# A change to a kernel

A Trainium2 kernel in raw Bass. Each change is traced through the code before it is run; then its result is given, and at the end why.

## The inputs

From the reference program:

~~~python
D_MODEL = 1024
BATCH = 1
SEQ = 256
DEPTH = 1
HEAD_DIM = 64
S5_CH = D_MODEL // 4
S5_GROUP = 16
S5_NGROUPS = S5_CH // S5_GROUP
S5_STATE = 64
S5_DT_MIN = 1e-3
S5_DT_MAX = 1e-1
MOBA_HEADS = D_MODEL // 128
MOBA_W = MOBA_HEADS * HEAD_DIM
MOBA_BLOCK = 256
MOBA_TOPK = 3
MOBA_QCHUNK = 32
ROPE_THETA = 500000.0
ROPE_DIMS = HEAD_DIM // 4
RET_HEADS = D_MODEL // 256
RET_W = RET_HEADS * HEAD_DIM
RET_CHUNK = 128
RET_ANGLE_BASE = 10000.0
MIX_W = S5_CH + MOBA_W + RET_W
SPLIT_SIZES = (S5_CH, MOBA_W, MOBA_W, MOBA_W, RET_W, RET_W, RET_W, RET_W)
IN_W = sum(SPLIT_SIZES)
SPLIT_POINTS = tuple(sum(SPLIT_SIZES[:i + 1]) for i in range(len(SPLIT_SIZES) - 1))
PEER_KEYS = 128
PEER_EXPERTS = PEER_KEYS * PEER_KEYS
PEER_HEADS = 8
PEER_TOPK = 16
PEER_QDIM = 128
PEER_CHUNK = 128
EPS = 1e-6
kernel_name = 'hymba_s5_moba_retnet_peer'
_drawn_inputs = setup_inputs
def setup_inputs(seed: int = 0) -> dict:
    key = jax.random.key(seed)
    ks = jax.random.split(key, 24)
    L, D, f32 = DEPTH, D_MODEL, jnp.float32
    nrm = lambda k, shp, sc: jax.random.normal(k, shp, f32) * sc
    gain = lambda k, n: 1.0 + 0.02 * jax.random.normal(k, (L, n), f32)
    return {
        'x': jax.random.normal(ks[0], (BATCH, SEQ, D), f32),
        'norm1_g': gain(ks[1], D),
        'w_in': nrm(ks[2], (L, D, IN_W), D ** -0.5),
        's5_lam_re': -0.5 + nrm(ks[3], (L, S5_NGROUPS, S5_STATE), 0.01),
        's5_lam_im': math.pi * jnp.arange(S5_STATE, dtype=f32) + nrm(ks[4], (L, S5_NGROUPS, S5_STATE), 0.01),
        's5_log_dt': jax.random.uniform(ks[5], (L, S5_NGROUPS), f32, math.log(S5_DT_MIN), math.log(S5_DT_MAX)),
        's5_b_re': nrm(ks[6], (L, S5_NGROUPS, S5_STATE, S5_GROUP), (2 * S5_GROUP) ** -0.5),
        's5_b_im': nrm(ks[7], (L, S5_NGROUPS, S5_STATE, S5_GROUP), (2 * S5_GROUP) ** -0.5),
        's5_c_re': nrm(ks[8], (L, S5_NGROUPS, S5_GROUP, S5_STATE), (2 * S5_STATE) ** -0.5),
        's5_c_im': nrm(ks[9], (L, S5_NGROUPS, S5_GROUP, S5_STATE), (2 * S5_STATE) ** -0.5),
        's5_d': nrm(ks[10], (L, S5_CH), 1.0),
        's5_w_glu': nrm(ks[11], (L, S5_CH, S5_CH), S5_CH ** -0.5),
        'moba_q_g': gain(ks[12], HEAD_DIM),
        'moba_k_g': gain(ks[13], HEAD_DIM),
        'mix_out_g': gain(ks[14], MIX_W),
        'w_out': nrm(ks[15], (L, MIX_W, D), 0.5 * MIX_W ** -0.5),
        'norm2_g': gain(ks[16], D),
        'peer_w_q': nrm(ks[17], (L, D, PEER_HEADS * PEER_QDIM), D ** -0.5),
        'peer_sub_keys': nrm(ks[18], (L, PEER_HEADS, 2, PEER_KEYS, PEER_QDIM // 2), (PEER_QDIM // 2) ** -0.5),
        'peer_u': nrm(ks[19], (L, PEER_EXPERTS, D), D ** -0.5),
        'peer_v': nrm(ks[20], (L, PEER_EXPERTS, D), D ** -0.5),
    }
def setup_inputs(seed=0):
    import zlib
    import numpy as np
    out = dict(_drawn_inputs(seed))
    spreads = {}
    factors = {'norm1_g': 3.977,
     's5_lam_re': 64.0,
     's5_lam_im': 28.024,
     's5_log_dt': 32.68,
     's5_b_re': 38.528,
     's5_b_im': 39.912,
     's5_c_re': 40.104,
     's5_c_im': 40.216,
     'moba_q_g': 8.0,
     'moba_k_g': 8.0,
     'mix_out_g': 6.727,
     'norm2_g': 8.0,
     'peer_w_q': 4.113,
     'peer_sub_keys': 4.102,
     'peer_u': 4.575,
     'peer_v': 4.104}
    for name, (base, spread) in spreads.items():
        noise = np.random.default_rng([zlib.crc32(name.encode()), seed]).standard_normal(out[name].shape)
        drawn = base * np.exp(spread * noise) if base else spread * noise
        out[name] = __import__('jax').numpy.asarray(drawn.astype(out[name].dtype))
    for name, factor in factors.items():
        out[name] = (out[name] * factor).astype(out[name].dtype)
    return out
~~~

## The kernel

This version passes the check below. Parts that the changes do not touch are left out, as marked.

~~~python
from contextlib import ExitStack
import numpy as np
import concourse.bass as bass
from concourse import mybir
F32 = mybir.dt.float32
F32R = mybir.dt.float32r
U32 = mybir.dt.uint32
ALU = mybir.AluOpType
ACT = mybir.ActivationFunctionType
AX = mybir.AxisListType
P = 128
S = 256
TT = S // P
D = 1024
KC = D // P
EPS = 1e-6
# ... lines 17 to 19 left out
S5_C = S5_CH // P
HD = 64
MH, MW = 8, 512
RH, RW = 4, 256
ROPE = HD // 4
SCALE = HD ** -0.5
MASKED = -1e30
NKEY = 128
EXPERTS = NKEY * NKEY
PH, PK = 8, 16
# ... lines 30 to 32 left out
FRONT = 5 * KC
TAIL = FRONT + 4 * KC
MIX_ORDER = (6, 7, 2, 3, 4, 5, 0, 1)
# ... lines 36 to 50 left out
ROUND = 1.5 * 2.0 ** 23
PI_LOW = 3.1415925
V_G1, V_G2, V_GM = 0, 8, 16
V_LR, V_LI, V_LDT = 24, 32, 40
V_D = 48
V_GQK = 50
# ... lines 57 to 67 stand in the diff
    return (1 + m // KC if m < FRONT else 6 + (m - FRONT) // KC), m % KC
class Chain:
    def __init__(self, eng, sem):
        self.eng, self.sem, self.n = eng, sem, 0
    def did(self, ins):
        self.n += 1
        ins.then_inc(self.sem, 1)
    def settle(self):
        self.eng.wait_ge(self.sem, self.n)
def build(nc, x, w_in, vecs, consts, rots, decay, mask, s5_b, s5_c, w_glu, w_out, w_q, keys, u_t, v, out, spill):
    with ExitStack() as ctx:
        def sb(name, shape, dt=F32):
            return ctx.enter_context(nc.sbuf_tensor(name, shape, dt))
        def sem(name):
            return ctx.enter_context(nc.semaphore(name))
# ... lines 83 to 99 left out
        ps = ctx.enter_context(nc.psum_tensor("ps", [P, 8, 512], F32))
# ... lines 101 to 117 left out
        qk = take(TT * 2 * MW).rearrange("p (t d) -> p t d", t=TT)
        mv = take(TT * MW).rearrange("p (t d) -> p t d", t=TT)
        ret = take(TT * 4 * RW).rearrange("p (t d) -> p t d", t=TT)
        uT = take(S5_C * S).rearrange("p (c t) -> p c t", c=S5_C)
        ymix = take(TT * D).rearrange("p (t d) -> p t d", t=TT)
        rot_tmp = ymix.rearrange("p t d -> p (t d)")
        r3 = lambda a, k: a.rearrange("p (k t) -> p k t", k=k)
        pc, pS, zb = (r3(take(S5_T * S), S5_T) for _ in range(3))
        squares = done_proj
        xr = xn.rearrange("p t d -> p (t d)").rearrange("p (j t) -> p j t", j=S5_T)
        att1 = take(MH * S).rearrange("p (g k) -> p g k", g=MH)
        att0 = ymix[:, :, S5_CH:S5_CH + MW].rearrange("p t (g k) -> p t g k", g=4)
# ... lines 130 to 136 left out
        tables = w_ring[1].rearrange("p k n -> p (k n)")
# ... lines 138 to 140 left out
        sc = take(TT * 2 * PH * NKEY).rearrange("p (t c h n) -> p t c h n", t=TT, c=2, h=PH)
        work = take(2 * PH * NKEY).rearrange("p (c h n) -> p c h n", c=2, h=PH)
        work2 = take(2 * PH * NKEY)
# ... lines 144 to 150 stand in the diff
        b_s = rawf[:, 2304:2304 + 512].rearrange("p (r j c) -> p r j c", r=2, j=S5_T)
        c_s = rawf[:, 2816:2816 + 512].rearrange("p (r j c) -> p r j c", r=2, j=S5_T)
        bb = rawf[:, 3328:3328 + 512].rearrange("p (r j c) -> p r j c", r=2, j=S5_T)
        c_neg = b_s
        silu_t = rawf[:, 3328:3328 + 512].rearrange("p (t d) -> p t d", t=TT)
# ... lines 156 to 163 left out
        params_in, s5_b_in, consts_in = sem("params_in"), sem("s5_b_in"), sem("consts_in")
# ... lines 165 to 172 left out
        turn_ready, phase_ready = sem("phase_turns_ready"), sem("phases_ready")
        bb_ready, bT_psum, bT_ready = sem("bb_ready"), sem("bT_in_psum"), sem("bT_ready")
        u_tok_ready, uT_psum, u_ready = sem("u_tok_ready"), sem("u_t_in_psum"), sem("u_ready")
        bu_psum = sem("bu_in_psum")
        proj_ready = sem("proj_ready")
# ... lines 178 to 184 stand in the diff
        ret_read, o_sq = sem("ret_scores_read"), sem("moba_out_squares")
        s_psum, s_read, max_ready, exp_ready = sem("scores_in_psum"), sem("scores_read"), sem("max_ready"), sem("exp_ready")
        pT_psum, pT_ready = sem("probs_t_in_psum"), sem("probs_t_ready")
# ... lines 188 to 208 left out
        V = nc.vector
        A = nc.scalar
        def cols(off, n):
            return vec[:, off:off + n]
# ... lines 213 to 221 left out
        dt, expo, mag, ang, kk, s1, c1, half = (tiny(8) for _ in range(8))
        ar, ai, den, fr, fi, q1, q2, q3 = (tiny(8) for _ in range(8))
        rest, power = tiny(8), tiny(8)
        phi, quarter, sums, qk_rstd = tiny(8), tiny(1), tiny(32), tiny(32)
        std = tiny(32)
        hmax, hsum = tiny(16), tiny(16)
# ... lines 228 to 246 left out
        def _(sp):
            sp.dma_start(vec[:], vecs).then_inc(params_in, 16)
            sp.dma_start(ident, consts[:, C_ID:C_ID + P]).then_inc(con_in, 16)
            for t in range(TT):
                sp.dma_start(xs[:, t, :], x[t * P:(t + 1) * P, :]).then_inc(x_in[t], 16)
            first = w_src[0].rearrange("(k p) n -> p k n", p=P)
            sp.dma_start(w_ring[0][:, 0:4, 0:S5_CH], first[:, 0:4]).then_inc(first_in, 16)
            sp.dma_start(times, consts[:, C_IOTA:C_N]).then_inc(times_in, 16)
            sp.dma_start(w_ring[0][:, 4:KC, 0:S5_CH], first[:, 4:KC]).then_inc(w_in_sem[0], 16)
# ... lines 256 to 262 stand in the diff
                    sp.dma_start(decay_s, decay).then_inc(consts_in, 16)
                    sp.wait_ge(u_psum, TT)
                elif 3 < n <= 8:
                    sp.wait_ge(lo_ready, KC * (n - W_SLOTS))
                elif n > 8:
                    sp.wait_ge(lo_ready, FRONT + KC * (n - W_SLOTS - 5))
                sp.dma_start(w_ring[n % W_SLOTS], w_src[n].rearrange("(k p) n -> p k n", p=P))\
                    .then_inc(w_in_sem[n % W_SLOTS], 16)
            def load_tile(weights, tile, s):
                sp.dma_start(raw[:, s, :], weights[tile]).then_inc(raw_in[s], 16)
            sp.wait_ge(ret_mix, 1)
            sp.wait_ge(moba_mix, 1)
            sp.wait_ge(s5_mix, 1)
            for s in range(UN):
                load_tile(u_t, s, s)
            sp.wait_ge(lo_ready, FRONT + 2 * KC)
            sp.dma_start(keys_s, keys).then_inc(keys_in, 16)
            def keys_turn(t, weights, nxt, store):
                for s in range(UN):
                    sp.wait_ge(lo_ready, TAIL + 8 * t + 2 * s + 2)
                    load_tile(weights, nxt + s, s)
                    if store and s % 2:
                        sp.wait_ge(act_ready, UN * t + s + 1)
# ... lines 286 to 290 left out
            for b in range(2):
                sp.wait_ge(spilled[b], 16 * (TURNS - 1))
            with sp.Fori(0, TURNS - 1) as t:
                for s in range(UN):
                    if s % 2:
                        sp.wait_ge(product_done, UN * t + s + 1)
                        sp.dma_start(acts[:, s - 1:s + 1, :].rearrange("p a t -> p (a t)"), spill[2 * t + s // 2])\
                            .then_inc(acts_in[s // 2], 16)
                    sp.wait_ge(v_lo_ready, 8 * t + 2 * s + 2)
                    load_tile(v, UN * t + s, s)
            for n in range(2 * TT):
                sp.wait_ge(sum_ready, n + 1)
# ... lines 303 to 307 left out
        def _(pe):
# ... lines 309 to 320 left out
            def drive(n):
                for r in range(2):
                    for jj in range(2):
                        j = 2 * (n % 2) + jj
                        mm = pe.matmul(ps[:, 6 + jj, r * S:(r + 1) * S], bT[32 * j:32 * j + 32, r * 2 + n // 2, :],
                                       uT[32 * j:32 * j + 32, n // 2, :], start=True, stop=True)
                mm.then_inc(bu_psum, 1)
# ... lines 328 to 349 left out
            def by_slices(n, ks):
                for k in ks:
                    m = KC * (n - 1) + k
                    if n == 1:
                        pe.wait_ge(th_ready, k + 1)
                        pe.wait_ge(tl_ready, k + 1)
                    if k == 0 and n == 2:
                        pe.wait_ge(turn_ready, 2)
                    if k == 0 and n >= 3:
                        pe.wait_ge(proj_ready, 2 * (n - 2))
                    pe.wait_ge(lo_ready, m + 1)
                    for t in range(TT):
                        r = slice(t * P, (t + 1) * P)
                        mm = halves_product(ps[:, 2 * ((n - 1) % 2) + t, :],
                                            [(h_hi[:, k, r], h_lo[:, k, r], w_hi[:, m % 4, :], w_lo[:, m % 4, :])],
                                            k == 0, k == KC - 1)
                    mm.then_inc(half_used, 1)
            def turn_heads(a):
                pe.wait_ge(rot_ready, a + 1)
# ... lines 369 to 375 left out
            def late_scores(i):
                if i:
                    pe.wait_ge(s_read, i)
                else:
                    pe.wait_ge(rotT_ready, 2)
                for h in (2 * i, 2 * i + 1):
                    for o_ in range(2):
                        r = slice(HD * o_, HD * (o_ + 1))
                        mm = pe.matmul(ps[:, 4 + o_, (h % 2) * S:(h % 2 + 1) * S], mqT[r, h, P:S], mkT[r, h, :],
                                       start=True, stop=True)
                mm.then_inc(s_psum, 1)
# ... lines 387 to 397 left out
            mm.then_inc(bT_psum, 1)
            by_slices(1, range(1, 3))
            pe.wait_ge(u_ready, 1)
# ... lines 401 to 429 stand in the diff
                for h in range(2):
                    for t in range(TT):
# ... lines 432 to 440 stand in the diff
                mm.then_inc(pT_psum, 1)
            pe.wait_ge(exp_ready, 8)
            pe.wait_ge(s_read, 3)
# ... lines 444 to 451 left out
            for h in range(2):
                for o_ in range(2):
                    r = slice(HD * o_, HD * (o_ + 1))
                    mm = pe.matmul(ps[:, 2 + o_, h * P:(h + 1) * P], rkT[r, h, P:S], rqT[r, h, P:S], start=True, stop=True)
            mm.then_inc(rs_psum, 1)
            pe.wait_ge(exp_ready, 16)
# ... lines 458 to 463 stand in the diff
                pe.matmul(ps[:, 2, h * HD:(h + 1) * HD], rP0[:, h, 0:P], ret[:, 0, vc], start=True, stop=True)
                o1 = ps[:, 2, RW + h * HD:RW + (h + 1) * HD]
                pe.matmul(o1, rP0[:, h, P:S], ret[:, 0, vc], start=True, stop=False)
                mm = pe.matmul(o1, rP1[:, h, :], ret[:, 1, vc], start=False, stop=True)
            mm.then_inc(ret_o_psum, 1)
            pe.wait_ge(ret_read, 1)
            for b in range(2):
                turn(b, [att1[:, 4 * b + h, P:S] for h in range(4)])
            pe.wait_ge(pT_ready, 4)
            for h in range(MH):
                g = 4 * (h % 2) + h // 2
# ... lines 475 to 489 stand in the diff
                c = slice(h * HD, (h + 1) * HD)
                pe.matmul(ps[:, 5, c], att1[:, g, 0:P], mv[:, 0, c], start=True, stop=False)
                mm = pe.matmul(ps[:, 5, c], att1[:, g, P:S], mv[:, 1, c], start=False, stop=True)
# ... lines 493 to 516 left out
            for n in range(2):
                for i, k in enumerate(MIX_ORDER):
# ... lines 519 to 524 left out
                    pe.wait_ge(lo_ready, FRONT + KC * n + i + 1)
# ... lines 526 to 595 left out
            def values_turn(t, first=False, last=False):
                for s in range(UN):
                    pe.wait_ge(w_ready, UN * t + s + 1)
                    for h in range(2):
                        pe.wait_ge(v_lo_ready, 8 * t + 2 * s + h + 1)
                        slot = 2 * (s % 2) + h
                        for tt_ in range(TT):
                            r = slice(tt_ * P, (tt_ + 1) * P)
                            mm = halves_product(ps[:, 4 + 2 * h + tt_, :],
                                                [(a_hi[:, s, r], a_lo[:, s, r], w_hi[:, slot, :], w_lo[:, slot, :])],
                                                first and s == 0, last and s == UN - 1)
                        mm.then_inc(half_used, 1)
            pe.wait_ge(group_done, S // GT)
            values_turn(0, first=True)
# ... lines 610 to 625 stand in the diff
            did, settle = ch.did, ch.settle
            n_var = [0]
            def step(ins):
                did(ins)
                settle()
            def tt(out_, a, b, op):
                return V.tensor_tensor(out_, a, b, op)
            def variance(sums_, at, n, scale, eps=EPS):
                V.tensor_scalar(std[:, at:at + n], sums_, scale, eps, ALU.mult, ALU.add).then_inc(var_ready, 1)
                n_var[0] += 1
                return n_var[0]
            def rstd_of(n_th, at, n, dst):
                dve.wait_ge(std_ready, n_th)
                return V.reciprocal(dst, std[:, at:at + n])
            V.memset(mv[:, 0, 0:P], 0.0).then_inc(zeros_ready, 1)
            V.memset(quarter, float(np.pi / 2)).then_inc(zeros_ready, 1)
            def transposed_low(gain, n, order=range(KC)):
                for i, k in enumerate(order):
                    dve.wait_ge(th_ready, n * KC + 2 * (i // 2) + 2)
                    V.scalar_tensor_tensor(h_lo[:, k, :], ps[:, k // 2, (k % 2) * S:(k % 2 + 1) * S], cols(gain + k, 1),
                                           h_hi[:, k, :].bitcast(F32), ALU.mult, ALU.subtract).then_inc(tl_ready, 1)
# ... lines 647 to 657 left out
            tt(expo, cols(V_LR, 8), dt, ALU.mult).then_inc(expo_ready, 1)
# ... lines 659 to 667 left out
            V.tensor_scalar(half, half, float(np.pi / 2), None, ALU.add).then_inc(ang_ready, 1)
# ... lines 669 to 675 left out
            x_var = variance(ss_x, 0, TT, 1.0 / D)
            for k in range(4, KC):
                dve.wait_ge(t_psum, k // 2 + 1)
# ... lines 679 to 696 stand in the diff
            did(tt(ar, mag, c1, ALU.mult))
            did(tt(ai, mag, s1, ALU.mult))
            settle()
            step(V.tensor_scalar(ar, ar, -1.0, None, ALU.add))
# ... lines 701 to 719 left out
            settle()
            did(tt(bb[:, 0], bb[:, 0], t_a, ALU.subtract))
# ... lines 722 to 765 stand in the diff
                dve.wait_ge(phase_ready, 2 * (n // 2) + 2)
                dve.wait_ge(bu_psum, n + 1)
                did(tt(drive_c, zr_p, pc[:, js], ALU.mult))
                did(tt(drive_s, zr_p, pS[:, js], ALU.mult))
                settle()
                did(tt(zr_p, zi_p, pS[:, js], ALU.mult))
                settle()
                did(tt(zi_p, zi_p, pc[:, js], ALU.mult))
                settle()
                did(tt(zr_p, zr_p, drive_c, ALU.add))
                did(tt(zi_p, zi_p, drive_s, ALU.subtract))
                settle()
                for jj in range(2):
                    for z in (zr_p, zi_p):
                        did(V.tensor_tensor_scan(z[:, jj], mag[:, 2 * n + jj:2 * n + jj + 1].to_broadcast([P, S]), z[:, jj],
                                                 0.0, ALU.mult, ALU.add))
                settle()
                did(tt(xr[:, js], zi_p, pc[:, js], ALU.mult))
                did(tt(zb[:, js], zi_p, pS[:, js], ALU.mult))
                settle()
                did(tt(pc[:, js], zr_p, pc[:, js], ALU.mult))
                tt(pS[:, js], zr_p, pS[:, js], ALU.mult).then_inc(states_ready, 1)
                dve.wait_ge(states_ready, n + 1)
                settle()
            def late_scores(i):
                dve.wait_ge(s_psum, i + 1)
                for o_ in range(2):
                    g = 4 * o_ + 2 * i
                    ins = V.scalar_tensor_tensor(att1[:, g:g + 2], ps[:, 4 + o_, :].rearrange("p (h k) -> p h k", h=2), SCALE,
                                                 mask_s.unsqueeze(1).to_broadcast([P, 2, S]), ALU.mult, ALU.add)
                    if o_:
                        ins.then_inc(s_read, 1)
                    else:
                        did(ins)
                settle()
# ... lines 801 to 820 stand in the diff
                                             mask_s[:, P:S].unsqueeze(1).to_broadcast([P, 4, P]), ALU.mult, ALU.add)
                if b:
                    ins.then_inc(s_read, 1)
                else:
# ... lines 825 to 833 stand in the diff
            did(V.scalar_tensor_tensor(g_c, silu_t, 1.0, g_c, ALU.add, ALU.mult))
            dve.wait_ge(rs_psum, 1)
            dec = decay_s.rearrange("p (h o) i -> p h o i", o=2)
            for o_ in range(2):
                ins = tt(rP0.rearrange("p (h o) i -> p h o i", o=2)[:, :, o_],
                         ps[:, o_, :].rearrange("p (h i) -> p h i", h=2), dec[:, :, o_], ALU.mult)
                if o_:
                    ins.then_inc(ret_read, 1)
            for o_ in range(2):
                ins = tt(rP1.rearrange("p (h o) i -> p h o i", o=2)[:, :, o_],
                         ps[:, 2 + o_, 0:256].rearrange("p (h i) -> p h i", h=2), dec[:, :, o_, 0:P], ALU.mult)
                if o_:
                    ins.then_inc(rp_ready, 1)
            dve.wait_ge(y_psum, 1)
            for c in range(S5_C):
                V.scalar_tensor_tensor(uT[:, c, :], uT[:, c, :], cols(V_D + c, 1), ps[:, 6, c * S:(c + 1) * S],
                                       ALU.mult, ALU.add).then_inc(y_lin, 1)
            dve.wait_ge(exp_ready, 16)
# ... lines 852 to 874 left out
            for t in range(TT):
                factor = hsum[:, 8 * t:8 * t + 8].rearrange("p (o p2) -> p o p2", o=2)
                ins = tt(by_g(ymix[:, t, S5_CH:S5_CH + MW]), by_g(ps[:, 4 + t, :]),
# ... lines 878 to 885 left out
            for t in range(TT):
                ins = V.tensor_scalar(ymix[:, t, 0:S5_CH], ps[:, 6, t * S5_CH:(t + 1) * S5_CH], rstd[:, 24 + t:25 + t], None,
# ... lines 888 to 919 left out
            shape = [P, PH, PK, PK]
# ... lines 921 to 966 left out
            def one_hots(t, first=False):
                for s in range(UN):
# ... lines 969 to 974 left out
                    for q in range(GT):
                        one = bass.ds(g * GT + q, 1)
                        ins = V.scalar_tensor_tensor(hot_gate[:, s % 2, q], iota_p.unsqueeze(1).to_broadcast([P, 2, NKEY]),
# ... lines 978 to 996 left out
            def product_low(t, s):
                dve.wait_ge(product_done, UN * t + s + 1)
                dve.wait_ge(wh_ready, UN * t + s + 1)
                tt(a_lo[:, s, :], weighted[:, s % 2, :], a_hi[:, s, :].bitcast(F32), ALU.subtract).then_inc(w_ready, 1)
            def value_low(t, s, h):
                slot = 2 * (s % 2) + h
                dve.wait_ge(hi_ready, TAIL + 2 * NT + 8 * t + 2 * s + h + 1)
                tt(w_lo[:, slot, :], raw[:, s, h * HALF:(h + 1) * HALF], w_hi[:, slot, :].bitcast(F32),
                   ALU.subtract).then_inc(v_lo_ready, 1)
# ... lines 1006 to 1019 left out
            for h in range(2):
                dve.wait_ge(half_used, TAIL + 4 * NT - 1 + h)
                for t in range(TT):
                    c = slice(h * HALF, (h + 1) * HALF)
                    tt(xs[:, t, c], xs[:, t, c], ps[:, 4 + 2 * h + t, :], ALU.add).then_inc(sum_ready, 1)
        @block.scalar
        def _(act):
            ch = Chain(act, act_steps)
            did, settle = ch.did, ch.settle
            n_std = [0]
            def root(n, at=0):
                n_std[0] += 1
                act.wait_ge(var_ready, n_std[0])
                A.activation(std[:, at:at + n], std[:, at:at + n], ACT.Sqrt).then_inc(std_ready, 1)
            def slices_high(ms):
                for m in ms:
                    n, k = slice_place(m)
                    if m % KC == 0:
                        act.wait_ge(w_in_sem[n % W_SLOTS], 16 * (n // W_SLOTS + 1))
# ... lines 1039 to 1046 stand in the diff
            def squares_x(t):
                act.wait_ge(x_in[t], 16)
                if t:
                    act.wait_ge(sumsq_x, t)
                A.activation(xn[:, t, :], xs[:, t, :], ACT.Square, accum_out=ss_x[:, t:t + 1]).then_inc(sumsq_x, 1)
            def phases(c):
# ... lines 1053 to 1058 stand in the diff
                A.activation(hT[:, k, :], ps[:, k // 2, (k % 2) * S:(k % 2 + 1) * S], ACT.Copy,
                             scale=cols(V_G1 + k, 1)).then_inc(full_act, 1)
            def rounded(ks):
                for k in ks:
                    act.wait_ge(full_act if k < 4 else full_dve, k % 4 + 1)
                    A.activation(h_hi[:, k, :], hT[:, k, :], ACT.Copy).then_inc(th_ready, 1)
            dst = [qk[:, :, 0:MW], qk[:, :, MW:2 * MW], ret[:, :, 0:2 * RW], ret[:, :, 2 * RW:4 * RW], mv]
            def projected(n):
                act.wait_ge(half_used, KC * (n + 1))
                for t in range(TT):
                    A.activation(dst[n][:, t, :], ps[:, 2 * (n % 2) + t, :], ACT.Copy,
                                 scale=rx[:, t:t + 1]).then_inc(proj_ready, 1)
# ... lines 1071 to 1086 stand in the diff
                A.activation(d_, ps[:, bank, :].rearrange("p (h k) -> p h k", h=4), ACT.Copy).then_inc(pT_ready, 1)
            squares_x(0)
            act.wait_ge(expo_ready, 1)
            A.activation(mag, expo, ACT.Exp).then_inc(mag_ready, 1)
# ... lines 1091 to 1100 left out
            A.activation(c1, half, ACT.Sin).then_inc(trig_ready, 1)
# ... lines 1102 to 1105 left out
            for t in range(TT):
                A.activation(u_tok[:, t, :], ps[:, 4 + 3 * t, 0:S5_CH], ACT.Copy,
                             scale=rx[:, t:t + 1]).then_inc(u_tok_ready, 1)
            slices_high(range(2, 3))
            act.wait_ge(zeros_ready, 2)
            phases(0)
            act.wait_ge(uT_psum, 1)
            A.activation(uT, ps[:, 5, :].rearrange("p (c t) -> p c t", c=S5_C), ACT.Copy).then_inc(u_ready, 1)
# ... lines 1114 to 1149 stand in the diff
            projected(4)
            for b in range(2):
                probs_back(b, 4 + b, att1[:, 4 * b:4 * b + 4, 0:P])
# ... lines 1153 to 1156 left out
            A.activation(squares[:, 512:1024], ps[:, 2, :], ACT.Square).then_inc(yc_sq, 1)
# ... lines 1158 to 1160 left out
            A.activation(uT, uT, ACT.Gelu_apprx_tanh).then_inc(y_ready, 1)
            for t in range(TT):
                act.wait_ge(o_psum, t + 1)
                A.activation(squares[:, 1024 + MW * t:1024 + MW * (t + 1)], ps[:, 4 + t, :], ACT.Square).then_inc(o_sq, 1)
            act.wait_ge(glu_psum, 1)
            A.activation(gate_s, ps[:, 7, :], ACT.Tanh, scale=0.5).then_inc(gate_ready, 1)
            root(8)
            root(16, 8)
            act.wait_ge(yaT_psum, 1)
            for t in range(TT):
# ... lines 1171 to 1178 stand in the diff
                    act.wait_ge(sum2_ready, TT * n + t + 1)
                    A.activation(done_proj[:, CHUNK * t:CHUNK * (t + 1)] if n == 0 else
                                 done_proj[:, 1024 + CHUNK * t:1024 + CHUNK * (t + 1)], xs[:, t, c], ACT.Square,
                                 accum_out=ss_2[:, 2 * n + t:2 * n + t + 1]).then_inc(sumsq_2, 1)
            root(TT)
            act.wait_ge(xn_ready, 1)
            A.activation(xn[:, 1, :], xs[:, 1, :], ACT.Copy, scale=rstd[:, 1:2]).then_inc(xn_ready, 1)
# ... lines 1186 to 1189 left out
            def queries(n):
                act.wait_ge(half_used, FRONT + KC * (3 + n))
                for h in range(4):
                    A.activation(pqT[:, 4 * n + h, :], ps[:, 4 * (1 - n) + h, 0:S], ACT.Copy).then_inc(pq_ready, 1)
# ... lines 1194 to 1206 left out
            def keys_turn(t, groups=None, first=False, first_group=False, extra=None):
                for s in range(UN):
# ... lines 1209 to 1217 left out
                    A.activation(acts[:, s, :], ps[:, s % 2, 0:S], ACT.Gelu_apprx_tanh).then_inc(act_ready, 1)
# ... lines 1219 to 1269 left out
        def _(pool):
            G = nc.gpsimd
            ch = Chain(pool, pool_steps)
            did, settle = ch.did, ch.settle
            def slices_low(ms):
                for m in ms:
                    n, k = slice_place(m)
                    pool.wait_ge(hi_ready, m + 1)
                    G.tensor_tensor(w_lo[:, m % 4, :], w_ring[n % W_SLOTS][:, k, :],
                                    w_hi[:, m % 4, :].bitcast(F32), ALU.subtract).then_inc(lo_ready, 1)
            for k in range(KC):
                pool.wait_ge(th_ready, k + 1)
                G.tensor_tensor(h_lo[:, k, :], hT[:, k, :], h_hi[:, k, :].bitcast(F32), ALU.subtract).then_inc(tl_ready, 1)
            slices_low(range(0, TAIL))
            def low(t):
                for s in range(UN):
                    for h in range(2):
                        pool.wait_ge(hi_ready, TAIL + 8 * t + 2 * s + h + 1)
                        slot = 2 * (s % 2) + h
                        G.tensor_tensor(w_lo[:, slot, :], raw[:, s, h * HALF:(h + 1) * HALF],
                                        w_hi[:, slot, :].bitcast(F32), ALU.subtract).then_inc(lo_ready, 1)
            with pool.Fori(0, TURNS) as t:
                low(t)
def host_constants():
    f = np.float32
    pos = np.arange(S, dtype=f)
    inv = (f(500000.0) ** (-np.arange(0, ROPE, 2, dtype=f) / f(ROPE))).astype(f)
    ang = pos[:, None] * inv[None, :]
    lin = np.linspace(0.0, 1.0, HD // 2, dtype=f)
# ... lines 1299 to 1305 stand in the diff
    decay = (decay * HD ** -0.5).astype(f)
    mask = np.zeros((P, S), f)
    mask[:, P:] = np.where(np.arange(P)[None, :] <= np.arange(P)[:, None], 0.0, MASKED)
    return consts, rots, decay, mask
def layout(inputs):
# ... lines 1311 to 1326 left out
    consts, rots, decay, mask = host_constants()
# ... lines 1328 to 1349 left out
~~~

## The check

Each version is built for the chip and then run in the instruction-level simulator with its race detector on. The run must end, and the outputs must be finite and agree with the reference within bounds. A version can fail by a data race, a semaphore race, a deadlock, NaN or inf, wrong values, a read of memory that it has not written, or a refusal by the build. The simulator fills memory that was never written with NaN and refuses most reads of bytes that still belong to an earlier tile.

## Change 1, to the kernel above

~~~diff
--- before.py
+++ after.py
@@ -57,11 +57,8 @@
 V_N = V_GQK + 2 * HD
 C_ID, C_IOTA = 0, P
 C_N = P + S
-C_RC = 0
-C_RS = C_RC + TT * (ROPE // 2)
-C_TC = C_RS + TT * (ROPE // 2)
-C_TS = C_TC + TT * (HD // 2)
-ROT_N = C_TS + TT * (HD // 2)
+ROPE_N = 2 * TT * ROPE
+TURN_N = 2 * TT * HD
 def slice_place(m):
     if FRONT <= m < FRONT + 2 * KC:
         return 6 + (m - FRONT) // KC, MIX_ORDER[m % KC]
@@ -144,7 +141,8 @@
         work3 = take(2 * PH * NKEY)
         rawf = raw[:].rearrange("p a b -> p (a b)")
         mask_s = rawf[:, 0:S]
-        rot = rawf[:, 256:256 + ROT_N]
+        both = lambda a: a.rearrange("p (f t d) -> p f t d", f=2, t=TT)
+        rope, ret_turn = both(rawf[:, 256:256 + ROPE_N]), both(rawf[:, 1024:1024 + TURN_N])
         u_tok = rawf[:, 512:1024].rearrange("p (t d) -> p t d", t=TT)
         glu_s = rawf[:, 1280:1280 + S5_C * S5_CH].rearrange("p (c n) -> p c n", c=S5_C)
         bT = rawf[:, 1792:1792 + 4 * P].rearrange("p (a s) -> p a s", a=4)
@@ -178,7 +176,7 @@
         states_ready, c_ready, y_psum, y_lin, y_ready = sem("states_ready"), sem("c_negated"), sem("y_in_psum"), sem("y_linear"), sem("y_ready")
         glu_psum, gate_ready, ya_ready = sem("glu_in_psum"), sem("glu_gate_ready"), sem("ya_ready")
         yaT_psum = sem("ya_t_in_psum")
-        qk_sq, qk_rstd_ready = sem("qk_squares"), sem("qk_rstd_ready")
+        qk_sq, qk_sums = sem("qk_squares"), sem("qk_sums_ready")
         rot_ready, ret_rot_ready = sem("rotated_ready"), sem("ret_rotated_ready")
         rotT_psum, rotT_ready = sem("rotated_t_in_psum"), sem("rotated_t_ready")
         retT_psum, retT_ready = sem("ret_rotated_t_in_psum"), sem("ret_rotated_t_ready")
@@ -256,7 +254,8 @@
             sp.dma_start(rawf[:, 2304:2816], s5_b).then_inc(s5_b_in, 16)
             for n in range(1, W_N):
                 if n == 3:
-                    sp.dma_start(rot, rots).then_inc(consts_in, 16)
+                    sp.dma_start(rawf[:, 256:256 + ROPE_N], rots[:, 0:ROPE_N]).then_inc(consts_in, 16)
+                    sp.dma_start(rawf[:, 1024:1024 + TURN_N], rots[:, ROPE_N:ROPE_N + TURN_N]).then_inc(consts_in, 16)
                     sp.dma_start(rawf[:, 2816:3328], s5_c).then_inc(consts_in, 16)
                     sp.dma_start(glu_s, w_glu.rearrange("(c p) n -> p c n", p=P)).then_inc(consts_in, 16)
                     sp.dma_start(mask_s, mask).then_inc(consts_in, 16)
@@ -401,29 +400,32 @@
             pe.wait_ge(bT_ready, 1)
             drive(0)
             by_slices(1, range(3, KC))
-            by_slices(2, range(0, 3))
+            by_slices(2, range(0, 6))
             pe.wait_ge(states_ready, 1)
+            pe.wait_ge(turn_ready, 2)
             drive(1)
-            by_slices(2, range(3, KC))
+            by_slices(2, range(6, KC))
+            by_slices(3, range(0, 3))
             turn_heads(0)
-            by_slices(3, range(0, 6))
+            by_slices(3, range(3, KC))
             pe.wait_ge(states_ready, 2)
             drive(2)
-            by_slices(3, range(6, KC))
-            by_slices(4, range(0, 2))
+            by_slices(4, range(0, 4))
             turn_heads(1)
-            by_slices(4, range(2, 4))
+            by_slices(4, range(4, 6))
             late_scores(0)
-            by_slices(4, range(4, 6))
+            by_slices(4, range(6, KC))
             late_scores(1)
-            by_slices(4, range(6, KC))
+            by_slices(5, range(0, 2))
             pe.wait_ge(s_read, 2)
             for h in range(4):
                 for o_ in range(2):
                     r = slice(HD * o_, HD * (o_ + 1))
                     mm = pe.matmul(ps[:, 4 + o_, h * P:(h + 1) * P], mqT[r, h, 0:P], mkT[r, h, 0:P], start=True, stop=True)
             mm.then_inc(s_psum, 1)
-            by_slices(5, range(0, 3))
+            by_slices(5, range(2, 4))
+            pe.wait_ge(states_ready, 3)
+            drive(3)
             pe.wait_ge(ret_rot_ready, 1)
             pe.wait_ge(proj_ready, 8)
             for a in range(2):
@@ -432,9 +434,7 @@
                         mm = pe.transpose(ps[:, 2 + a, h * S + t * P:h * S + (t + 1) * P],
                                           ret[:, t, a * RW + h * P:a * RW + (h + 1) * P], ident)
             mm.then_inc(retT_psum, 1)
-            by_slices(5, range(3, KC))
-            pe.wait_ge(states_ready, 3)
-            drive(3)
+            by_slices(5, range(4, KC))
             def turn(bank, blocks):
                 for h, src in enumerate(blocks):
                     mm = pe.transpose(ps[:, bank, h * P:(h + 1) * P], src, ident)
@@ -458,6 +458,15 @@
             pe.wait_ge(pT_ready, 2)
             for b in range(2):
                 turn(4 + b, [att0[:, b, h, :] for h in range(4)])
+            pe.wait_ge(c_ready, 1)
+            for c in range(S5_C):
+                pe.wait_ge(states_ready, 2 * c + 2)
+                signs = ((c_s[:, 0], pc), (c_neg[:, 0], zb), (c_neg[:, 1], xr), (c_neg[:, 1], pS))
+                for n, (w, st) in enumerate(signs):
+                    for j in range(4):
+                        mm = pe.matmul(ps[32 * j:32 * j + 32, 6, c * S:(c + 1) * S], w[:, 4 * c + j, :], st[:, 4 * c + j],
+                                       start=(n == 0), stop=(n == len(signs) - 1))
+            mm.then_inc(y_psum, 1)
             pe.wait_ge(rp_ready, 1)
             for h in range(RH):
                 vc = slice(2 * RW + h * HD, 2 * RW + (h + 1) * HD)
@@ -475,15 +484,6 @@
                 c = slice(h * HD, (h + 1) * HD)
                 mm = pe.matmul(ps[:, 4, c], att0[:, g // 4, g % 4, :], mv[:, 0, c], start=True, stop=True)
             mm.then_inc(o_psum, 1)
-            pe.wait_ge(c_ready, 1)
-            for c in range(S5_C):
-                pe.wait_ge(states_ready, 2 * c + 2)
-                signs = ((c_s[:, 0], pc), (c_neg[:, 0], zb), (c_neg[:, 1], xr), (c_neg[:, 1], pS))
-                for n, (w, st) in enumerate(signs):
-                    for j in range(4):
-                        mm = pe.matmul(ps[32 * j:32 * j + 32, 6, c * S:(c + 1) * S], w[:, 4 * c + j, :], st[:, 4 * c + j],
-                                       start=(n == 0), stop=(n == len(signs) - 1))
-            mm.then_inc(y_psum, 1)
             pe.wait_ge(pT_ready, 6)
             for h in range(MH):
                 g = 4 * (h % 2) + h // 2
@@ -610,16 +610,6 @@
             with pe.Fori(1, TURNS - 1) as t:
                 values_turn(t)
             values_turn(TURNS - 1, last=True)
-        def rotation(src, heads, m, cos, sin, scratch):
-            views = []
-            for t in range(TT):
-                x_ = src[:, t, 0:heads * HD].rearrange("p (h d) -> p h d", d=HD)
-                size = heads * m
-                ta, tb = (scratch[:, (2 * t + i) * size:(2 * t + i + 1) * size].rearrange("p (h d) -> p h d", h=heads)
-                          for i in range(2))
-                co, si = (rot[:, o_ + t * m:o_ + (t + 1) * m].unsqueeze(1).to_broadcast([P, heads, m]) for o_ in (cos, sin))
-                views.append((x_[:, :, 0:m], x_[:, :, m:2 * m], co, si, ta, tb))
-            return views
         @block.vector
         def _(dve):
             ch = Chain(dve, dve_steps)
@@ -679,18 +669,18 @@
                 V.tensor_scalar(hT[:, k, :], ps[:, k // 2, (k % 2) * S:(k % 2 + 1) * S], cols(V_G1 + k, 1), None,
                                 ALU.mult).then_inc(full_dve, 1)
             dve.wait_ge(full_dve, 4)
-            def phase_turns(c):
+            def phase_turns(c, bank):
                 js = slice(4 * c, 4 * c + 4)
-                turns = ps[:, 2:4, :].rearrange("p b (j t) -> p b j t", j=2)
+                turns = ps[:, bank:bank + 2, :].rearrange("p b (j t) -> p b j t", j=2)
                 pair = lambda a: a.rearrange("p (b j) t -> p b j t", b=2)
                 now = times.unsqueeze(1).unsqueeze(1).to_broadcast([P, 2, 2, S])
                 rate = phi[:, js].rearrange("p (b j) -> p b j", b=2).unsqueeze(3).to_broadcast([P, 2, 2, S])
                 step(tt(turns, now, rate, ALU.mult))
                 step(V.tensor_scalar(pair(xr[:, js]), turns, ROUND, None, ALU.add))
-                step(V.scalar_tensor_tensor(pair(zb[:, js]), pair(xr[:, js]), -ROUND, turns, ALU.add, ALU.subtract))
-                V.scalar_tensor_tensor(xr[:, js], zb[:, js], -1.0, zb[:, js], ALU.mult, ALU.max).then_inc(turn_ready, 1)
+                V.scalar_tensor_tensor(pair(zb[:, js]), pair(xr[:, js]), -ROUND, turns, ALU.add, ALU.subtract)\
+                    .then_inc(turn_ready, 1)
             dve.wait_ge(times_in, 16)
-            phase_turns(0)
+            phase_turns(0, 2)
             rstd_of(x_var, 0, TT, rx[:, 0:TT]).then_inc(rx_ready, 1)
             dve.wait_ge(mag_ready, 1)
             dve.wait_ge(trig_ready, 1)
@@ -722,44 +712,23 @@
             settle()
             tt(bb[:, 1], bb[:, 1], t_b, ALU.add).then_inc(bb_ready, 1)
             dve.wait_ge(bb_ready, 1)
-            dve.wait_ge(turn_ready, 1)
-            phase_turns(1)
-            dve.wait_ge(turn_ready, S5_C)
-            def rotate(views):
-                for x1, x2, co, si, ta, tb in views:
-                    did(tt(ta, x2, si, ALU.mult))
-                    did(tt(tb, x1, si, ALU.mult))
-                settle()
-                for x1, x2, co, si, ta, tb in views:
-                    did(tt(x1, x1, co, ALU.mult))
-                    did(tt(x2, x2, co, ALU.mult))
-                settle()
-                for x1, x2, co, si, ta, tb in views:
-                    did(tt(x1, x1, ta, ALU.subtract))
-                    ins = tt(x2, x2, tb, ALU.add)
-                    if ta is not views[-1][4]:
-                        did(ins)
-                return ins
-            def heads(a):
-                h4 = qk[:, :, a * MW:(a + 1) * MW].rearrange("p t (h d) -> p t h d", d=HD)
-                d_ = slice(16 * a, 16 * a + 16)
+            def rotate(x_, m, tables, scratch):
+                heads = x_.shape[2]
+                cos, sin = (tables[:, f].unsqueeze(2).to_broadcast([P, TT, heads, 2 * m]) for f in range(2))
+                turned = scratch.rearrange("p (t h d) -> p t h d", t=TT, h=heads)
+                did(tt(turned[:, :, :, 0:m], x_[:, :, :, m:2 * m], sin[:, :, :, 0:m], ALU.mult))
+                did(tt(turned[:, :, :, m:2 * m], x_[:, :, :, 0:m], sin[:, :, :, m:2 * m], ALU.mult))
+                settle()
+                step(tt(x_, x_, cos, ALU.mult))
+                return tt(x_, x_, turned, ALU.add)
+            def by_head(a):
+                return qk[:, :, a * MW:(a + 1) * MW].rearrange("p t (h d) -> p t h d", d=HD)
+            def head_sums(a):
                 dve.wait_ge(qk_sq, a + 1)
-                step(V.tensor_reduce(sums[:, d_].rearrange("p (t h) -> p t h", t=TT),
-                                     mv.rearrange("p t (h d) -> p t h d", d=HD), AX.X, ALU.add))
-                n_th = variance(sums[:, d_], 0, 16, 1.0 / HD)
-                for t in range(TT):
-                    did(tt(h4[:, t], h4[:, t], cols(V_GQK + a * HD, HD).unsqueeze(1).to_broadcast([P, MH, HD]), ALU.mult))
-                settle()
-                rstd_of(n_th, 0, 16, qk_rstd[:, d_]).then_inc(qk_rstd_ready, 1)
-                dve.wait_ge(qk_rstd_ready, a + 1)
-                for t in range(TT):
-                    r_v = qk_rstd[:, 16 * a + 8 * t:16 * a + 8 * t + 8].unsqueeze(2).to_broadcast([P, MH, HD])
-                    did(tt(h4[:, t], h4[:, t], r_v, ALU.mult))
-                settle()
-                rotate(rotation(qk[:, :, a * MW:(a + 1) * MW], MH, ROPE // 2, C_RC, C_RS, rot_tmp[:, 1024:2048]))\
-                    .then_inc(rot_ready, 1)
-                dve.wait_ge(rot_ready, a + 1)
-                settle()
+                V.tensor_reduce(sums[:, 16 * a:16 * a + 16].rearrange("p (t h) -> p t h", t=TT),
+                                mv.rearrange("p t (h d) -> p t h d", d=HD), AX.X, ALU.add).then_inc(qk_sums, 1)
+            def gain(a, first, n):
+                return cols(V_GQK + a * HD + first, n).unsqueeze(1).unsqueeze(1).to_broadcast([P, TT, MH, n])
             zr_p, zi_p = ps[:, 6:8, 0:S], ps[:, 6:8, S:2 * S]
             def states(n):
                 js = slice(2 * n, 2 * n + 2)
@@ -801,20 +770,45 @@
                 dve.wait_ge(s_read, i + 1)
                 for o_ in range(2):
                     g = 4 * o_ + 2 * i
-                    V.tensor_reduce(hmax[:, 8 + g:10 + g], att1[:, g:g + 2], AX.X, ALU.max, negate=True)                        .then_inc(max_ready, 1)
+                    did(V.tensor_reduce(hmax[:, 8 + g:10 + g], att1[:, g:g + 2], AX.X, ALU.max, negate=True))
+                settle()
+                pick = lambda a, order: a[:, 8:16].rearrange(order, o=2)[:, :, 2 * i:2 * i + 2]
+                tt(pick(hmax, "p (o h) -> p o h"), pick(hmax, "p (o h) -> p o h"), pick(qk_rstd, "p (h o) -> p o h"),
+                   ALU.mult).then_inc(max_ready, 1)
             states(0)
-            dve.wait_ge(consts_in, 80)
-            heads(0)
+            dve.wait_ge(turn_ready, 1)
+            phase_turns(1, 6)
+            dve.wait_ge(turn_ready, S5_C)
+            dve.wait_ge(consts_in, 96)
+            did(tt(cols(V_GQK + HD + ROPE, HD - ROPE), cols(V_GQK + HD + ROPE, HD - ROPE), cols(V_GQK + ROPE, HD - ROPE),
+                   ALU.mult))
+            head_sums(0)
+            q4, k4 = by_head(0), by_head(1)
+            step(tt(q4[:, :, :, 0:ROPE], q4[:, :, :, 0:ROPE], gain(0, 0, ROPE), ALU.mult))
+            rotate(q4[:, :, :, 0:ROPE], ROPE // 2, rope, rot_tmp[:, 1024:1280]).then_inc(rot_ready, 1)
+            dve.wait_ge(rot_ready, 1)
+            settle()
+            states(1)
+            head_sums(1)
+            dve.wait_ge(qk_sums, 2)
+            qk_var = variance(sums, 0, 32, 1.0 / HD)
+            step(tt(k4, k4, gain(1, 0, HD), ALU.mult))
+            step(rstd_of(qk_var, 0, 32, qk_rstd))
+            step(tt(k4, k4, qk_rstd[:, 16:32].rearrange("p (t h) -> p t h", t=TT).unsqueeze(3).to_broadcast([P, TT, MH, HD]),
+                    ALU.mult))
+            rotate(k4[:, :, :, 0:ROPE], ROPE // 2, rope, rot_tmp[:, 1024:1280]).then_inc(rot_ready, 1)
+            dve.wait_ge(rot_ready, 2)
+            settle()
             V.tensor_scalar(c_neg, c_s, -1.0, None, ALU.mult).then_inc(c_ready, 1)
             dve.wait_ge(c_ready, 1)
-            states(1)
-            heads(1)
+            states(2)
+            late_scores(0)
+            late_scores(1)
             dve.wait_ge(proj_ready, 6)
-            rotate(rotation(ret, 2 * RH, HD // 2, C_TC, C_TS, rot_tmp[:, 1024:2048])).then_inc(ret_rot_ready, 1)
+            rotate(ret[:, :, 0:2 * RW].rearrange("p t (h d) -> p t h d", d=HD), HD // 2, ret_turn, rot_tmp[:, 1024:2048])\
+                .then_inc(ret_rot_ready, 1)
             dve.wait_ge(ret_rot_ready, 1)
             settle()
-            late_scores(0)
-            late_scores(1)
             dve.wait_ge(s_psum, 3)
             for b in range(2):
                 ins = V.scalar_tensor_tensor(att0[:, b], ps[:, 4 + b, :].rearrange("p (h k) -> p h k", h=4), SCALE,
@@ -825,9 +819,9 @@
                     did(ins)
             settle()
             dve.wait_ge(s_read, 3)
-            V.tensor_reduce(hmax[:, 0:8].rearrange("p (t g) -> p t g", t=TT), att0, AX.X, ALU.max,
-                            negate=True).then_inc(max_ready, 1)
-            states(2)
+            step(V.tensor_reduce(hmax[:, 0:8].rearrange("p (t g) -> p t g", t=TT), att0, AX.X, ALU.max, negate=True))
+            by_o = hmax[:, 0:8].rearrange("p (o h) -> p o h", o=2)
+            tt(by_o, by_o, qk_rstd[:, 0:8].rearrange("p (h o) -> p o h", o=2), ALU.mult).then_inc(max_ready, 1)
             states(3)
             dve.wait_ge(silu_ready, 1)
             g_c = ret[:, :, 3 * RW:4 * RW]
@@ -1039,8 +1033,8 @@
                     if m >= 4:
                         act.wait_ge(half_used, m - 3)
                     A.activation(w_hi[:, m % 4, :], w_ring[n % W_SLOTS][:, k, :], ACT.Copy).then_inc(hi_ready, 1)
-            def transposed_high(gain, n, order=range(KC)):
-                for i, k in enumerate(order):
+            def transposed_high(gain, n, order=range(KC), first=0):
+                for i, k in enumerate(order, first):
                     act.wait_ge(t_psum, 4 * n + i // 2 + 1)
                     A.activation(h_hi[:, k, :], ps[:, k // 2, (k % 2) * S:(k % 2 + 1) * S], ACT.Copy,
                                  scale=cols(gain + k, 1)).then_inc(th_ready, 1)
@@ -1053,6 +1047,8 @@
                 js = slice(4 * c, 4 * c + 4)
                 act.wait_ge(turn_ready, c + 1)
                 A.activation(pS[:, js], zb[:, js], ACT.Sin, scale=-2 * PI_LOW).then_inc(phase_ready, 1)
+                did(A.activation(xr[:, js], zb[:, js], ACT.Abs))
+                settle()
                 A.activation(pc[:, js], xr[:, js], ACT.Sin, bias=quarter, scale=-2 * PI_LOW).then_inc(phase_ready, 1)
             def full(k):
                 act.wait_ge(t_psum, k // 2 + 1)
@@ -1071,16 +1067,18 @@
             def square_heads(n):
                 act.wait_ge(proj_ready, 2 * n + 2)
                 if n:
-                    act.wait_ge(qk_rstd_ready, 1)
+                    act.wait_ge(qk_sums, 1)
                 A.activation(mv, dst[n], ACT.Square).then_inc(qk_sq, 1)
             def heads_back(a, d_):
                 act.wait_ge(rotT_psum, a + 1)
                 A.activation(d_, ps[:, 4:6, :].rearrange("p b (h t) -> p (b h) t", h=2), ACT.Copy).then_inc(rotT_ready, 1)
             def exps(places):
                 for a, g in places:
-                    A.activation(a, a, ACT.Exp, bias=hmax[:, g:g + 1], accum_out=hsum[:, g:g + 1]).then_inc(exp_ready, 1)
+                    q_at_ = 8 * (g // 8) + 2 * (g % 4) + g % 8 // 4
+                    A.activation(a, a, ACT.Exp, bias=hmax[:, g:g + 1], scale=qk_rstd[:, q_at_:q_at_ + 1],
+                                 accum_out=hsum[:, g:g + 1]).then_inc(exp_ready, 1)
             def late_exps(i):
-                act.wait_ge(max_ready, 2 * i + 2)
+                act.wait_ge(max_ready, i + 1)
                 exps([(att1[:, g, :], 8 + g) for g in (2 * i, 2 * i + 1, 4 + 2 * i, 5 + 2 * i)])
             def probs_back(n, bank, d_):
                 act.wait_ge(pT_psum, n + 1)
@@ -1114,36 +1112,36 @@
             slices_high(range(3, 4))
             act.wait_ge(bT_psum, 1)
             A.activation(bT, ps[:, 6, :].rearrange("p (a s) -> p a s", a=4), ACT.Copy).then_inc(bT_ready, 1)
-            slices_high(range(4, 5))
-            phases(1)
-            slices_high(range(5, 11))
+            slices_high(range(4, 11))
             projected(0)
             square_heads(0)
-            slices_high(range(11, 15))
-            root(16)
-            slices_high(range(15, 19))
+            slices_high(range(11, 16))
+            phases(1)
+            slices_high(range(16, 19))
             projected(1)
             square_heads(1)
+            slices_high(range(19, 23))
             heads_back(0, mqT)
-            slices_high(range(19, 24))
-            root(16)
-            slices_high(range(24, 27))
+            slices_high(range(23, 26))
+            root(32)
+            slices_high(range(26, 28))
             projected(2)
-            slices_high(range(27, 29))
+            slices_high(range(28, 31))
             heads_back(1, mkT)
-            slices_high(range(29, 35))
+            slices_high(range(31, 34))
             late_exps(0)
+            slices_high(range(34, 35))
+            late_exps(1)
             projected(3)
-            late_exps(1)
             slices_high(range(35, 37))
-            act.wait_ge(max_ready, 5)
-            exps([(att0[:, g // 4, g % 4, :], g) for g in range(4)])
-            slices_high(range(37, 38))
-            exps([(att0[:, g // 4, g % 4, :], g) for g in range(4, MH)])
-            slices_high(range(38, 39))
             act.wait_ge(retT_psum, 1)
             A.activation(rqT, ps[:, 2, :].rearrange("p (h t) -> p h t", h=2), ACT.Copy).then_inc(retT_ready, 1)
             A.activation(rkT, ps[:, 3, :].rearrange("p (h t) -> p h t", h=2), ACT.Copy).then_inc(retT_ready, 1)
+            slices_high(range(37, 38))
+            act.wait_ge(max_ready, 3)
+            exps([(att0[:, g // 4, g % 4, :], g) for g in range(4)])
+            slices_high(range(38, 39))
+            exps([(att0[:, g // 4, g % 4, :], g) for g in range(4, MH)])
             slices_high(range(39, 40))
             act.wait_ge(proj_ready, 8)
             A.activation(silu_t, ret[:, :, 3 * RW:4 * RW], ACT.Tanh, scale=0.5).then_inc(silu_ready, 1)
@@ -1171,8 +1169,10 @@
                 A.activation(squares[:, S5_CH * t:S5_CH * (t + 1)], ps[:, 6, t * S5_CH:(t + 1) * S5_CH], ACT.Square,
                              accum_out=ss_x[:, t:t + 1]).then_inc(ya_sq, 1)
             root(TT, 24)
-            transposed_high(V_GM, 1, MIX_ORDER)
-            slices_high(range(FRONT + 4, FRONT + 2 * KC))
+            transposed_high(V_GM, 1, MIX_ORDER[0:6])
+            slices_high(range(FRONT + 4, FRONT + 6))
+            transposed_high(V_GM, 1, MIX_ORDER[6:8], 6)
+            slices_high(range(FRONT + 6, FRONT + 2 * KC))
             for n in range(2):
                 for t in range(TT):
                     c = slice(CHUNK * n, CHUNK * (n + 1))
@@ -1299,7 +1299,8 @@
     rang = pos[:, None] * (f(10000.0) ** (-lin)).astype(f)[None, :]
     tile = lambda a: a.astype(f).reshape(TT, P, -1).transpose(1, 0, 2).reshape(P, -1)
     consts = np.concatenate([np.eye(P, dtype=f), np.broadcast_to(np.arange(S, dtype=f), (P, S))], axis=1)
-    rots = np.concatenate([tile(np.cos(ang)), tile(np.sin(ang)), tile(np.cos(rang)), tile(np.sin(rang))], axis=1)
+    twice = lambda a, sign: np.concatenate([sign * a, a], axis=1)
+    rots = np.concatenate([tile(twice(f_(a), sign)) for a in (ang, rang) for f_, sign in ((np.cos, 1), (np.sin, -1))], axis=1)
     log_g = np.log(1.0 - 2.0 ** (-5.0 - np.arange(RH, dtype=np.float64)))
     diff = np.arange(S)[None, :] - np.arange(P)[:, None]
     decay = np.where(diff[:, None, :] >= 0, np.exp(np.maximum(diff, 0)[:, None, :] * log_g[None, :, None]), 0.0)
~~~

### Trace

Step 1, hunks in order.
- Constants: ROPE_N = 64, TURN_N = 256.
- Views: `rope` is rawf 256:320, `ret_turn` is rawf 1024:1280.
- Semaphores: qk_rstd_ready goes, qk_sums comes.
- SP: the table load becomes two DMAs on consts_in.
- PE: by_slices, drives, turn_heads, late scores and retT interleave anew; the y product (bank 6) moves ahead of rp_ready.
- `rotation` helper removed.
- DVE: phase_turns takes a bank (2, then 6) and drops |frac|; rotation rewritten; q rstd leaves q and enters hmax; order of states changed.
- ACT: transposed_high gains `first`; phases computes Abs; exps take a scale from qk_rstd; late_exps waits i + 1; slice order changed; MIX part split.
- Host: rots becomes [cos,cos] and [-sin,sin].

Step 2, tables. `twice` gives 16 columns per token for ang and 64 for rang. After `tile`, the widths are 32+32+128+128 = 320 = ROPE_N + TURN_N, in order f, t, d, as `both` reads them. First half: x1·cos + x2·(-sin). Second half: x2·cos + x1·sin. Both `turned` writes read x_ before `step(tt(x_, x_, cos...))`, with a settle between. Scratch: 2·8·16 = 256 fits 1024:1280; 2·8·64 = 1024 fits 1024:2048.

Step 3, table placement. rawf 256:320 and 1024:1280 miss mask (0:256), u_tok (512:1024) and glu_s (1280:1792). Could `times` or another buffer occupy 1024:1280? Its definition is in left-out lines, so this stays open. consts_in now gets six DMAs (rope, turn, c, glu, mask, decay), 96 in all, and `dve.wait_ge(consts_in, 96)` takes the full sum.

Step 4, phase turns in PSUM. phase_turns(1, 6) writes banks 6 and 7. Do drive(0) values still live there? It follows states(0), which ends in a states_ready wait and settle. drive(1) waits `states_ready, 1` and `turn_ready, 2`; turn_ready is on the last op that reads `turns`. The ACT read of bank 6 for bT precedes drive(0) through bT_ready. by_slices(2) still waits turn_ready 2 at k = 0, now stricter than needed. DVE reaches turn 2 with only drive(0) and phases(0), both issued earlier, so this is delay and not a cycle.

Step 5, Abs. xr held rounded values; DVE's last read of xr carries turn_ready, which ACT waits on. ACT writes xr = |zb|, settles, and then takes Sin into pc. The same-engine read is covered by `did` and `settle`. states(n) waits for both phase_ready increments (2, or 4 for n = 2 and 3) before it overwrites xr and zb. The value equals the removed max(-z, z). The Trainium skill's page on ScalarE activation LUTs lists abs as filler in every set.

Step 6, algebra. q is multiplied by its gain in dims 0:16 only; k's gain in 16:64 is multiplied by q's. The products match, and the rope dims get their gain before rotation. The vec write is `did`, settled by the next step, long before gain(1, 0, HD). q rstd is positive per row, so exp(rstd·a − rstd·max) keeps the softmax. The masked -1e30 times an rstd stays finite.

Step 7, indices. For att1, g = 8 + 4o + h: q_at_ = 8 + 2h + o, which is token tile 1, head 2h + o. For g = 13, 8 + 2 + 1 = 11, head 3. For att0, g = 5 gives 3. DVE's `"p (h o) -> p o h"` picks the same columns. hmax is settled before its in-place multiply; qk_rstd came through `step`; ACT is ordered by max_ready. Counts 1, 2, 3 match late_exps(0), late_exps(1) and the att0 wait.

Step 8, mv and squares. square_heads(1) overwrites mv after qk_sums 1, on the reduce that read it. projected(4) overwrites mv after root(32), which waits on a variance issued after qk_sums 2. DVE rewrites q and k only after qk_sq 1 and 2. std has 32 columns. One variance and one root replace two of each, so the paired counters agree.

Step 9, deadlock by hand.
- ACT slices 11..15 need half_used up to 12: by_slices(2, 0..5) gives 14. phases(1) needs turn 2.
- Slices 16..18 need 15: after drive(1), m = 14.
- square_heads(1) needs qk_sums 1, whose DVE side needs qk_sq 1 and consts.
- Slices 19..22 need 19: by_slices(3, 0..2) gives 19. heads_back(0) needs turn_heads(0), on rot_ready 1.
- Slices 23..25 need 22: m = 19..21 already have their high parts.
- root(32) needs states(1), fed by drive(1). Slices 26, 27 need 24: m = 23 is rounded.
- Slices 28..30 need 27: by_slices(4, 0..3) gives 28, after states_ready 2.
- Slices 31..33 need 30: by_slices(4, 4..5) gives 30.
- late_exps(0) needs DVE states(2), fed by drive(2) and phases(1), then late_scores(0).
- Slice 34 needs 31. late_exps(1) needs s_psum 2; by_slices(4, 6..7) uses m = 30, 31, ready.
- Slices 35, 36 need 33: by_slices(5, 0..1) uses m = 32, 33, ready.
- retT_psum: PE needs s_read 2, m = 34, 35, states 3, ret_rot_ready and proj_ready 8; all precede it.
- Slices 37, 38, 39 need 34, 35, 36; by_slices(5, 4) uses m = 36, ready. No cycle.

Step 10, PSUM in that order. retT goes to banks 2 and 3 after proj_ready 8, the last ACT read of by_slices(4). by_slices(5) uses banks 0 and 1 after proj_ready 6, which covers projected(2). drive(3) writes banks 6, 7 after states_ready 3; the fused late scores stay in 4 and 5. turn_heads(1)'s reuse of 4 and 5 is guarded, if at all, in left-out lines the diff does not alter.

Step 11, y moved. PE waits c_ready 1 and states_ready 2, 4. DVE runs states(3) and reaches rp_ready with no wait on y_psum, so no cycle. Bank 6 is free after states(3); neighbours use 4, 5 and 2. For each c, every 32-partition quadrant's group opens and closes before the next c, so the clearing rule in the Trainium skill's PSUM page does no harm. y_psum no longer implies o_psum 1, but ACT's printed reader of bank 4 waits o_psum.

Step 12, MIX split. First call i = 0..5, t_psum up to 7; second i = 6, 7, t_psum 8. th_ready still totals 8 more. Slice FRONT + 4 now needs half_used FRONT + 1 before the last two transposes are rounded. That holds if PE waits per slice; the waits at lines 519 to 524 are left out. The printed per-slice lo_ready wait and DVE's per-pair th_ready wait fit it.

Step 13, legality. Broadcasts have three free dims, as the existing turns do. Each DVE op has at most one PSUM tensor input. The GpSimd code is unchanged.

Step 14, weighing. Nothing printed fails. The riskiest new access is the second phase_turns in banks 6 and 7, closed by `pe.wait_ge(turn_ready, 2)` before drive(1). Left open are the unseen placement at rawf 1024:1280 and the unseen MIX waits. The forecast is a pass.

Verdict before the run: it passes the check (chance of passing: 77 in 100).

### Result

The version failed with a data race.

~~~text
PsumBankConflict: PSUM bank conflict (core 0): PE WRITE(ps) and the earlier DVE READ(ps) both use PSUM bank 6, partitions 0-31, and nothing orders them: the earlier instruction is DVE instruction #153 and engine PE is only synchronized with DVE instructions through #139.
Prior Instruction I-2650 : DVE TensorTensor out=[dt.float32@routing_set+27648:[[32768, 128], [1, 512]]] in=[dt.float32@ps_set+3072:[[4096, 128], [512, 2], [1, 256]], dt.float32@routing_set+27648:[[32768, 128], [1, 512]]] op=AluOpType.mult  update:S[states_ready]++1
Current Instruction I-715 :  PE Matmult wait:S[states_ready]>=2 out=[dt.float32@ps_set+3072:[[4096, 32], [1, 256]]] in=[dt.float32@routing_set+24064:[[32768, 128], [1, 256]], dt.float32@raw_set+2816:[[4096, 128], [1, 32]]] start_tensor_calc=True stop_tensor_calc=False tile_size=(128, 32) tile_position=(0, 0) 
~~~

## Trying a fix

The PE side is the first y matmul: c = 0, input pc at 24064, output bank 6, behind `states_ready` 2. The DVE side writes 27648 = 24064 + 2048 + 6·256, which is pS slice 6:8, so it is the last product of `states(3)`. `states` issues 14 operations; #139 is therefore the operation just before `states(3)`, the `hmax` product behind `max_ready`, which PE knows through `exp_ready` 16. `zr_p` and `zi_p` still occupy banks 6 and 7. The wait `2 * c + 2` proves pc and pS ready for c = 0, not bank 6 free. The move of the y product ahead of `pe.wait_ge(rp_ready, 1)` exposed this, since DVE raises `rp_ready` after `states(3)`. A repair must order the first y write after the fourth `states_ready`. Strengthening that wait keeps the product in its new place.

~~~diff
--- before.py
+++ after.py
@@ -461,5 +461,5 @@
             pe.wait_ge(c_ready, 1)
             for c in range(S5_C):
-                pe.wait_ge(states_ready, 2 * c + 2)
+                pe.wait_ge(states_ready, 2 * S5_C)
                 signs = ((c_s[:, 0], pc), (c_neg[:, 0], zb), (c_neg[:, 1], xr), (c_neg[:, 1], pS))
                 for n, (w, st) in enumerate(signs):
~~~

`2 * S5_C` is 4, the count raised by the last bank 6 read of `states(3)`, so both column halves start after every use of `zr_p` and `zi_p`. No cycle arises: `states(3)` needs `drive(3)` and the phases, both issued before this wait, and DVE asks for `y_psum` only later. Bank 7 is covered as well. The remaining risk is a second fault in the left-out placements or waits that this message hid. Chance of passing: 85 in 100.

The patched version passed the check.

The run confirms that the y matmuls need the fourth `states_ready` before they write bank 6; it was in the simulator, and the patched version was not run on a chip. The patch cures the fault. At c = 1 the same wait adds no order. At c = 0 it ends the overlap with `states(3)`, and that overlap in bank 6 was the fault itself. Placing the block behind `pe.wait_ge(rp_ready, 1)` again would also order it, but would take back that move.

## Why change 1 failed

The rule that decides the case is in the message and in the Trainium skill's PSUM page: accesses by two engines to one bank and quadrant must be ordered. Before the change, the y product stood behind `pe.wait_ge(rp_ready, 1)`, which covered the weak count at c = 0.

A chip could be harmed when the two overlap in time (not run). By that page, such an overlap raises PSUM_COLLISION and spoils reads. The y product also overwrites columns 0:256 of bank 6, which hold the first half of `zr_p`, so even a write without a same-cycle collision could corrupt the scan state.

The trace in hindsight. Step 11 went wrong. It wrote "PE waits c_ready 1 and states_ready 2, 4" and then "Bank 6 is free after states(3)", without asking which of the two counts guards the first write. It used `rp_ready` only to rule out a cycle and did not ask what order the block lost by moving in front of that wait.

Step 10 had even placed drive(3) in banks 6 and 7 after `states_ready` 3, for `states(3)` to consume, yet step 14 named the `phase_turns` write as the riskiest access. Its "Nothing printed fails" is false too, since the wait, the y matmuls and `states` are all printed. The patched version takes the larger count for both trips. The counts in steps 7 and 9 hold on recount.

To carry over. When a matmul block moves ahead of a wait, take each loop trip with its real semaphore value, the first included, and check that the waits before it cover every other engine's earlier accesses to the PSUM bank and quadrants that the output touches, and not only the readiness of its inputs.
